# A change to a kernel

A Trainium2 kernel in raw Bass. Each change is traced through the code before it is run; then its result is given, and at the end why.

## The inputs

From the reference program:

~~~python
D_MODEL = 1024
BATCH = 1
SEQ = 256
DEPTH = 2
N_MIXERS = 2
N_CONV = (DEPTH + 1) // 2
N_ATTN = DEPTH // 2
CONV_WIDTH = 31
N_HEADS = 8
HEAD_DIM = D_MODEL // (2 * N_HEADS)
V_DIM = 2 * HEAD_DIM
Q_BLOCK = 128
NUM_BUCKETS = 32
MAX_EXACT = NUM_BUCKETS // 2
MAX_DISTANCE = 128
D_FF = int(math.ceil(8 * D_MODEL / 3 / 256) * 256)
PLE_DIM = 256
EPS = 1e-6
DEPTH_2 = 1
CHUNK = 64
SGU_BLOCK = 128
D_A = 1024
A_GROUPS = 8
A_GROUP_DIM = D_A // A_GROUPS
D_B = 1024
POOL_WINDOWS = (2, 4, 8, 16)
B_GROUPS = len(POOL_WINDOWS)
B_GROUP_DIM = D_B // B_GROUPS
D_C = 1024
CONV_WIDTH_2 = 3
N_BRANCH = 3
SPLIT_SIZES = (D_A, D_A, D_A, D_B, D_B, D_C, D_C, D_C, D_C, N_BRANCH * D_MODEL)
N_IN = sum(SPLIT_SIZES)
SPLIT_OFFSETS = tuple(int(o) for o in np.cumsum(SPLIT_SIZES)[:-1])
RMS_EPS = 1e-6
LN_EPS = 1e-5
_drawn_inputs = setup_inputs
def setup_inputs(seed=0):
    out = dict(first_inputs(seed))
    for name, value in second_inputs(seed + 1).items():
        if name != "x":
            out[name + "_2"] = value
    return out
def setup_inputs(seed=0):
    import zlib
    import numpy as np
    out = dict(_drawn_inputs(seed))
    spreads = {}
    factors = {'conv_b_pw1': 3.064,
     'conv_ln_b': 3.394,
     'attn_q_norm_g': 2.681,
     'attn_k_norm_g': 2.743,
     'attn_lambda_k2': 4.135,
     'ple_norm_g': 5.14,
     'sgu_ln_g_2': 8.0,
     'sgu_ln_b_2': 48.807,
     'sgu_b_2': 8.0,
     'pool_b_2': 8.0,
     'pool_scale_2': 3.62,
     'conv_b_2': 50.073,
     'attn_lambda_k1': 2.856}
    for name, (base, spread) in spreads.items():
        noise = np.random.default_rng([zlib.crc32(name.encode()), seed]).standard_normal(out[name].shape)
        drawn = base * np.exp(spread * noise) if base else spread * noise
        out[name] = __import__('jax').numpy.asarray(drawn.astype(out[name].dtype))
    for name, factor in factors.items():
        out[name] = (out[name] * factor).astype(out[name].dtype)
    return out
~~~

## The kernel

This version passes the check below. Parts that the changes do not touch are left out, as marked.

~~~python
import math
from contextlib import ExitStack
import numpy as np
import concourse.bass as bass
from concourse import mybir
F32 = mybir.dt.float32
F32R = mybir.dt.float32r
I32 = mybir.dt.int32
ALU = mybir.AluOpType
ACT = mybir.ActivationFunctionType
AX = mybir.AxisListType.X
P = 128
SEQ, D = 256, 1024
TT = SEQ // P
KB = D // P
# ... lines 16 to 21 left out
EPS = 1e-6
# ... lines 23 to 25 left out
WINDOWS = (2, 4, 8, 16)
HALF = 2048
RAW, SPLIT = 4, 3
# ... lines 29 to 34 stand in the diff
          ("wout", 4)]
G, NPIECE = {}, 0
for _name, _n in STREAM:
    G[_name] = NPIECE
# ... lines 39 to 54 left out
LANE, QUADS, ROUNDS = 32, 4, 8
SPREAD = 4 * (ROUNDS - 1) + SEQ
HELD_PIECE = 13
def build(nc, ws, x_tok, p_feat, par, rows, lam_rows, rel, onehot, sgu_w, pool_m, toep, u_scr, out):
    ctx = ExitStack()
    with ctx:
        def sb(name, shape, dt=F32):
            return ctx.enter_context(nc.sbuf_tensor(name, shape, dt))
        def sem(name):
            return ctx.enter_context(nc.semaphore(name))
        raw = sb("raw", [P, RAW, HALF])
        w_hi = sb("w_hi", [P, SPLIT, HALF], F32R)
        w_lo = sb("w_lo", [P, SPLIT, HALF], F32R)
        h = sb("h", [P, TT, D])
        x_hi = sb("x_hi", [P, KB, SEQ], F32R)
        x_lo = sb("x_lo", [P, KB, SEQ], F32R)
        z_hi = sb("z_hi", [P, KB, SEQ], F32R)
        z_lo = sb("z_lo", [P, KB, SEQ], F32R)
        prm = sb("prm", [P, PCOLS])
        ident = sb("ident", [P, P])
        ones = sb("ones", [P, P])
        st = sb("st", [P, 96])
        st2 = sb("st2", [P, 64])
# ... lines 78 to 84 left out
        banks = [ctx.enter_context(nc.psum_tensor(f"bank{b}", [P, 512], F32)) for b in range(8)]
# ... lines 86 to 94 left out
        v_f = view(0, KB, SEQ)
        x_s = view(4336, TT, D)
        inv_d = view(11760, P)
# ... lines 98 to 102 left out
        slot = {f: f if f < CONV_PE else CONV_PE + (f - CONV_PE) % 3 for f in range(KB)}
        y = view(4336, KB, SEQ)
        sq = view(6384, KB, SEQ)
        sq_x = view(6384, TT, D)
        row_b2 = view(8432, D)
        p_t0 = view(9456, 2, SEQ)
# ... lines 109 to 114 stand in the diff
        silu_t = view(1024, 2, 256)
        hid = view(1536, 2, 256)
        gate_t = view(2048, 2, 512)
        prod_t = view(3072, 2, 512)
        junk = view(4096, D)
# ... lines 120 to 132 left out
        av = view(2048, TT, D)
# ... lines 134 to 140 left out
        final_row = view(14336, D)
        pm = view(15360, 4, 384)
        junk_v = view(10240, TT, D)
        junk_f = view(8192, D)
# ... lines 145 to 158 left out
        hi_done, lo_done, w_used = sem("hi_done"), sem("lo_done"), sem("w_used")
        pe_filled = sem("pe_filled")
        bank_free = [sem(f"bank_free{b}") for b in range(8)]
        dve_step, pool_step = sem("dve_step"), sem("pool_step")
        ev = {}
        def S(name):
            if name not in ev:
                ev[name] = sem(name)
            return ev[name]
        def lo_ready(eng, g):
            if g in POOL_LO:
                eng.wait_ge(S("lo_pool"), POOL_LO.index(g) + 1)
            else:
                eng.wait_ge(lo_done, g + 1 - len([p for p in POOL_LO if p < g]))
        def col(name, i=0, n=1):
            return prm[:, PCOL[name] + i:PCOL[name] + i + n]
# ... lines 175 to 179 left out
        def _(sp):
            for t in range(TT):
                sp.dma_start(h[:, t, :], x_tok[t * P:(t + 1) * P, :]).then_inc(S(f"ld_h{t}"), 16)
            for g in range(NPIECE):
                if g >= RAW:
                    lo_ready(sp, g - RAW)
# ... lines 186 to 195 stand in the diff
        @block.tensor
        def _(pe):
            released = [None] * 8
            frees = [0] * 8
            count = {"filled": 0, "gain": 0}
            def begin(b):
                if released[b]:
                    pe.wait_ge(*released[b])
            def end(key, b, ins, piece=None, release=None):
                if release is None:
                    frees[b] += 1
                    release = (bank_free[b], frees[b])
                if piece is None:
                    ins.then_inc(pe_filled, 1)
                    count["filled"] += 1
                    filled[key] = (pe_filled, count["filled"], b, release)
                else:
                    ins.then_inc(w_used, 1)
                    filled[key] = (w_used, piece + 1, b, release)
                released[b] = release
            def mm3(dst, s_hi, s_lo, m_hi, m_lo, first, last):
                pe.matmul(dst, s_hi, m_hi, start=first, stop=False)
                pe.matmul(dst, s_hi, m_lo, start=False, stop=False)
                return pe.matmul(dst, s_lo, m_hi, start=False, stop=last)
            def tok(ap, k, t):
                return ap[:, k, t * P:(t + 1) * P]
# ... lines 222 to 228 stand in the diff
                    for t in range(TT):
                        b = t
                        if ready:
                            ready(a, t)
# ... lines 233 to 240 stand in the diff
                        if a == 1:
                            end((key, t), b, ins, g0 + 1 if t == 1 else None, release(t) if release else None)
                        elif t == 1:
                            ins.then_inc(w_used, 1)
                        for step in hooks.get((a, t), ()):
                            step()
                    if a == 0 and between:
                        between()
            def transpose_job(key, src, wait, gain, direct=False):
# ... lines 250 to 261 left out
            def h_release(m, n):
                return lambda t: (S("h_done"), 4 * m + 2 * n + t + 1)
# ... lines 264 to 269 left out
            def ready_from(m):
                def ready(a, t):
# ... lines 272 to 303 left out
            def ffn(layer, m):
# ... lines 305 to 342 left out
                for i in range(GU):
                    token_chunk(("gu", layer, i), g0 + gu_at(i), x_hi, x_lo, ready=ready_from(m) if i == 0 else None,
                                release=lambda t: (S("hidden"), 2 * (GU * layer + i) + t + 1),
                                between=(lambda: hidden_job(i - 1)) if i else None,
                                hooks=later(m, 1) if i == 0 else {})
# ... lines 348 to 350 left out
            def ple(layer, m):
                g0 = G[f"ple{layer}"]
                token_chunk(("ple", layer, 0), g0, x_hi, x_lo, ready=ready_from(m), hooks=later(m, 1))
                token_chunk(("ple", layer, 1), g0 + 2, x_hi, x_lo, between=lambda: h_jobs(m + 1, 0))
            def keep_warm(times, b):
                begin(b)
                for _ in range(times):
                    pe.transpose(banks[b][:, 0:P], ident[:, :], ident[:, :])
# ... lines 359 to 371 left out
            def pw1(f):
                q = PW_AT[f]
                feature_piece(("pw1", f), G["pw1"] + q, (0, 1, 4, 7)[q % 4], (S("u"), q + 1),
                              ready=(lambda n: wait_job(("x", n, 0), ("x", n, 1))) if q == 0 else None)
# ... lines 376 to 402 left out
            pe.matmul(banks[0][:, 0:SEQ], inv_d, y_part, start=True, stop=False)
# ... lines 404 to 408 left out
            pe.wait_ge(S("p_split"), 1)
            lo_ready(pe, G["proj0"])
# ... lines 411 to 436 stand in the diff
            def logits(hd):
                def go():
                    j, b0 = hd % 4, 4 + 2 * (hd % 2)
                    for c in range(2):
                        begin(b0 + c)
                        r = slice(c * HD, (c + 1) * HD)
                        pe.matmul(banks[b0 + c][:, 0:SEQ], q_f[r, j, P:SEQ], k_f[r, j, :], start=True, stop=True)
                        ins = pe.matmul(banks[b0 + c][:, SEQ:384], q_f[r, j, 0:P], k_f[r, j, 0:P], start=True, stop=True)
# ... lines 445 to 485 left out
            token_chunk(("q", 1), g + 4, x_hi, x_lo,
                        hooks={(0, 1): [qk_jobs(0, 0)], (1, 0): [qk_jobs(0, 1)], (1, 1): [group_logits(0), logits(1)]})
            token_chunk(("k", 1), g + 6, x_hi, x_lo,
                        hooks={(0, 0): [logits(2)], (0, 1): [weights(0)], (1, 0): [logits(3)]})
            token_chunk(("v", 0), g + 8, x_hi, x_lo, release=lambda t: (S("v_copied"), t + 1),
                        hooks={(0, 0): [weights(1)], (0, 1): [qk_jobs(1, 0)], (1, 0): [weights(2)]})
            token_chunk(("v", 1), g + 10, x_hi, x_lo, release=lambda t: (S("v_copied"), t + 3),
                        hooks={(0, 0): [qk_jobs(1, 1)], (0, 1): [group_logits(4), logits(5)],
# ... lines 494 to 596 left out
        def take(eng, key):
            s, v, b, _ = filled[key]
            eng.wait_ge(s, v)
            return banks[b], bank_free[b]
# ... lines 601 to 603 left out
        def _(pool):
            n = [0]
            def link(ins):
                n[0] += 1
                ins.then_inc(pool_step, 1)
                pool.wait_ge(pool_step, n[0])
# ... lines 610 to 654 left out
            pool.tensor_tensor(y_part, y_part, y[:, 2, :], ALU.add).then_inc(S("y_part"), 1)
# ... lines 656 to 659 left out
            for n_ in range(2):
                for t in range(TT):
                    c = slice(n_ * 512, (n_ + 1) * 512)
                    pool.tensor_tensor(h[:, t, c], h[:, t, c], row_b2[:, c], ALU.add).then_inc(S("h_biased"), 1)
# ... lines 664 to 669 stand in the diff
            pool.wait_ge(S("toep_out"), 16)
            pool.dma_start(toep_t[:, :, 0:SEQ], bass.AP(toep.tensor, P - 1, [[383, P], [P * 384, HEADS], [1, SEQ]])) \
# ... lines 672 to 678 stand in the diff
                link(pool.tensor_scalar(st2[:, c], st[:, 48 + 8 * n_:56 + 8 * n_], 1.0 / P, EPS, ALU.mult, ALU.add))
                pool.tensor_tensor(st2[:, c], st2[:, c], st2[:, 56:57].to_broadcast([P, 8]), ALU.pow).then_inc(S("o_r"), 1)
# ... lines 681 to 689 stand in the diff
            pool.wait_ge(S("sgu_ready"), 2)
            pool.dma_start(pool_row, bcast(rows, 3, 2)).then_inc(S("ld_pool"), 16)
            for t in range(TT):
                for q in range(2):
# ... lines 694 to 703 stand in the diff
            def feed(to):
                while fed[0] <= min(to, NPIECE - 1):
                    g = fed[0]
                    act.wait_ge(raw_loaded[g % RAW], 16 * (g // RAW + 1))
                    if g >= SPLIT:
                        act.wait_ge(w_used, g - SPLIT + 1)
                    act.activation(w_hi[:, g % SPLIT, :], raw[:, g % RAW, :], ACT.Copy).then_inc(hi_done, 1)
                    fed[0] += 1
            def ahead(g):
                feed(g + SPLIT - 1)
# ... lines 714 to 718 left out
            def split_hi(key, dst, k0, w):
                freed(act, ("tr",) + key)
                src = stage[:, job_no[key] % 2, :].rearrange("p (k c) -> p k c", k=4)
                act.activation(dst[:, k0:k0 + 4, w], src, ACT.Copy).then_inc(S("t_hi"), 1)
            def h_split(m, n):
                for t in range(TT):
                    split_hi((m, n, t), x_hi, 4 * n, slice(t * P, (t + 1) * P))
            def scaled_hi(m, n, t, gname):
                bank, _ = take(act, ("tr", m, n, t))
                for k in range(4):
                    ins = act.activation(x_hi[:, 4 * n + k, t * P:(t + 1) * P], bank[:, k * P:(k + 1) * P], ACT.Copy,
                                         scale=col(gname, 4 * n + k))
# ... lines 731 to 742 stand in the diff
                act.activation(dst[:, k0:k0 + 4, w], src, ACT.Copy).then_inc(S("t_hi"), 1)
            def ffn(layer, m, gname):
                g0 = G[f"ffn{layer}"]
                def hidden_hi(i):
                    bank, _ = take(act, ("tr", "hid", layer, i))
                    k0 = (2 * i) % KB
                    act.activation(z_hi[:, k0:k0 + 2, :], bank[:, :].rearrange("p (k s) -> p k s", k=2),
                                   ACT.Copy).then_inc(S("t_hi"), 1)
                for i in range(GU):
# ... lines 752 to 756 left out
                    else:
                        act.wait_ge(S("r_done"), m + 1)
                    for t in range(TT):
# ... lines 760 to 762 left out
                        act.activation(silu_t[:, t, :], bank[:, 0:256], ACT.Silu,
                                       scale=st2[:, 2 * m + t:2 * m + t + 1]).then_inc(S("silu"), 1)
# ... lines 765 to 780 left out
            def ple(layer, m):
                g0 = G[f"ple{layer}"]
                for n in range(2):
                    ahead(g0 + 2 * n)
                    if n:
                        h_split(m + 1, 0)
                        h_stats(m + 1, 0)
                    ahead(g0 + 2 * n + 1)
                    for t in range(TT):
                        bank, free = take(act, (("ple", layer, n), t))
                        if n == 0 and t == 0:
                            act.wait_ge(S("r_done"), m + 1)
                        if n:
                            act.wait_ge(S("gate_used"), 4 * layer + t + 1)
# ... lines 795 to 801 stand in the diff
            def proj_copy(layer):
                for t in range(TT):
                    for n in range(2):
                        bank, free = take(act, ("proj", layer, t, n))
                        act.activation(pp[:, t, n * 512:(n + 1) * 512], bank[:, :], ACT.Copy).then_inc(free, 1)
# ... lines 807 to 813 left out
            act.activation(x_s[:, 0, :], h[:, 0, :], ACT.Copy, scale=st2[:, 48:49]).then_inc(S("x_scaled"), 1)
# ... lines 815 to 821 left out
            def sigmoid(f):
# ... lines 823 to 826 left out
                act.activation(sig[:, q % 2, :], bank[:, SEQ:2 * SEQ], ACT.Sigmoid, bias=col("b_g", f)).then_inc(S("sig"), 1)
# ... lines 828 to 872 left out
            for f in range(4):
                act.wait_ge(S("centred"), f + 1)
                act.activation(sq[:, 2 * f:2 * f + 2, :], y[:, 2 * f:2 * f + 2, :], ACT.Square).then_inc(S("y_sq"), 1)
            table(ACT.Silu)
# ... lines 877 to 891 stand in the diff
                act.activation(pp[:, t, n_ * 512:(n_ + 1) * 512], bank[:, :], ACT.Copy).then_inc(free, 1)
            ahead(G["pw2"] + 2)
            ahead(G["pw2"] + 3)
            h_split(0, 0)
            h_stats(0, 0)
            h_stats(0, 1)
            h_split(0, 1)
# ... lines 899 to 902 left out
            act.activation(st[:, 90:92], st[:, 88:90], ACT.Exp).then_inc(S("lam_exp"), 1)
            p_split(1)
            act.wait_ge(S("r_done"), 3)
            act.wait_ge(S("attn_small"), 3)
            g = G["qkv"]
            def qk_evac(hg, i):
                for t in range(TT):
# ... lines 910 to 912 left out
                    act.activation(qk_t[:, i, t, :], bank[:, :], ACT.Copy, scale=st2[:, 4 + t:5 + t]).then_inc(free, 1)
                for t in range(TT):
# ... lines 915 to 917 left out
                    act.activation(sq_t[:, t, :], qk_t[:, i, t, :], ACT.Square).then_inc(S("qk_sq"), 1)
            def qk_features(hg, i):
                for t in range(TT):
# ... lines 921 to 923 left out
                    act.activation((q_f, k_f)[i][:, :, t * P:(t + 1) * P],
                                   bank[:, :].rearrange("p (j s) -> p j s", j=4), ACT.Copy,
                                   scale=st[:, 92 + i:93 + i]).then_inc(free, 1)
            def exps(hd):
                act.wait_ge(S("lg_read"), 2 * hd + 2)
                v, c0 = lg[hd % 2], 4 * (hd % 2)
                for lo, w, c in ((0, SEQ, 2), (SEQ, SEQ, 3), (2 * SEQ, P, 0), (2 * SEQ + P, P, 1)):
                    ins = act.activation(v[:, lo:lo + w], v[:, lo:lo + w], ACT.Exp, scale=-1.0,
                                         bias=st[:, 64 + c0 + c:65 + c0 + c], accum_out=st[:, 72 + c0 + c:73 + c0 + c])
# ... lines 933 to 941 left out
            def o_squares(pair):
                freed(act, ("pv", pair))
                for j in range(4):
# ... lines 945 to 947 left out
                    act.activation(sq_o[:, j % 2, :], oo[:, t, hd * P:(hd + 1) * P], ACT.Square,
                                   accum_out=st[:, 48 + 8 * (hd // 4) + 4 * t + hd % 4:
# ... lines 950 to 1000 left out
            h_split(3, 0)
            h_stats(3, 0)
            h_stats(3, 1)
            table(ACT.Silu)
# ... lines 1005 to 1011 stand in the diff
                for n in range(2):
                    ahead(G[name] + 2 * n + 1)
                    for t in range(TT):
# ... lines 1015 to 1017 left out
                        act.activation(dst[:, t, n * 512:(n + 1) * 512], bank[:, :], func, scale=st2[:, 10 + t:11 + t],
# ... lines 1019 to 1023 left out
            for t in range(TT):
                act.activation(junk_v[:, t, :], av[:, t, :], ACT.Square, bias=st[:, 20 + t:21 + t],
                               accum_out=st[:, 22 + t:23 + t]).then_inc(S("v_var"), 1)
            evac("au", ACT.Gelu_apprx_tanh, au)
            evac("az", ACT.Silu, az)
            for n in range(2):
# ... lines 1030 to 1034 left out
                for t in range(TT):
                    bank, free = take(act, (("ga", n), t))
                    act.activation(gate[:, t, n * 512:(n + 1) * 512], bank[:, :], ACT.Sigmoid,
                                   scale=st2[:, 10 + t:11 + t]).then_inc(free, 1)
# ... lines 1039 to 1042 left out
            for n in range(2):
# ... lines 1044 to 1049 left out
                for t in range(TT):
# ... lines 1051 to 1053 left out
                    act.activation(az[:, t, n * 512:(n + 1) * 512], bank[:, :], ACT.Silu,
                                   scale=st2[:, 10 + t:11 + t]).then_inc(free, 1)
            ahead(G["poolw"])
            for n in range(2):
# ... lines 1058 to 1062 left out
                for t in range(TT):
                    bank, free = take(act, (("gb", n), t))
                    freed(act, (("wa", n), t))
                    act.activation(gate[:, t, n * 512:(n + 1) * 512], bank[:, :], ACT.Sigmoid,
                                   scale=st2[:, 10 + t:11 + t]).then_inc(free, 1)
# ... lines 1068 to 1071 left out
            for j in range(KB):
# ... lines 1073 to 1078 left out
                act.activation(c_h[:, s, :], bank[:, 0:SEQ], ACT.Copy).then_inc(S("c_hc"), 1)
                ahead(g + 1)
                act.wait_ge(S("c_zr"), j + 1)
                act.activation(c_s[:, s, :], c_z[:, s, :], ACT.Silu).then_inc(S("c_silu"), 1)
                act.wait_ge(S("yc"), j + 1)
                act.activation(z_hi[:, j, :], c_f[:, s, :], ACT.Copy).then_inc(S("yc_hi"), 1)
            for n in range(2):
                ahead(G["gc"] + 2 * n + 1)
                for t in range(TT):
                    bank, free = take(act, (("gc", n), t))
                    freed(act, (("wb", n), t))
                    act.activation(gate[:, t, n * 512:(n + 1) * 512], bank[:, :], ACT.Sigmoid,
                                   scale=st2[:, 10 + t:11 + t]).then_inc(free, 1)
            ahead(G["wc"] + 2)
            for t in range(TT):
                plain_hi(("merged", 0, t), x_hi, 0, slice(t * P, (t + 1) * P))
            ahead(G["wc"] + 3)
            for t in range(TT):
# ... lines 1097 to 1106 stand in the diff
            n = [0]
            def link(ins):
                n[0] += 1
                ins.then_inc(dve_step, 1)
                dve.wait_ge(dve_step, n[0])
            def feed(to):
                while fed[0] <= min(to, NPIECE - 1):
                    g = fed[0]
                    fed[0] += 1
                    if g in POOL_LO:
                        continue
                    dve.wait_ge(hi_done, g + 1)
                    dve.tensor_tensor(w_lo[:, g % SPLIT, :], raw[:, g % RAW, :], w_hi[:, g % SPLIT, :].bitcast(F32),
                                      ALU.subtract).then_inc(lo_done, 1)
            def ahead(g):
                feed(g + SPLIT - 1)
            def rsqrt(src, v, yy, tmp, scale, eps, done, fill={}):
                if not isinstance(src, list):
                    src, v, yy, tmp = [src], [v], [yy], [tmp]
                ts, tt, stt = dve.tensor_scalar, dve.tensor_tensor, dve.scalar_tensor_tensor
                steps = [lambda i: ts(v[i], src[i], scale, eps, ALU.mult, ALU.add),
                         lambda i: ts(yy[i].bitcast(I32), v[i].bitcast(I32), 1, None, ALU.logical_shift_right),
                         lambda i: ts(yy[i].bitcast(I32), yy[i].bitcast(I32), -1.0, float(0x5F3759DF), ALU.mult, ALU.add)]
                steps += [lambda i: tt(tmp[i], yy[i], yy[i], ALU.mult),
                          lambda i: stt(out=tmp[i], in0=v[i], scalar=-0.5, in1=tmp[i], op0=ALU.mult, op1=ALU.mult),
                          lambda i: stt(out=yy[i], in0=tmp[i], scalar=1.5, in1=yy[i], op0=ALU.add, op1=ALU.mult)] * 3
                at = [0] * len(src)
                for j, step in enumerate(steps):
                    for i in range(len(src)):
                        if j:
                            dve.wait_ge(dve_step, at[i])
                        ins = step(i)
                        if j == len(steps) - 1 and i == len(src) - 1:
                            ins.then_inc(done, 1)
                        else:
                            n[0] += 1
                            at[i] = n[0]
                            ins.then_inc(dve_step, 1)
                    if j in fill:
                        fill[j]()
                if len(src) > 1:
                    dve.wait_ge(dve_step, n[0])
# ... lines 1149 to 1151 left out
            def gain_block(key, gain):
# ... lines 1153 to 1156 left out
                dve.tensor_tensor(stage[:, s, :].rearrange("p (k c) -> p k c", k=4),
                                  bank[:, :].rearrange("p (k c) -> p k c", k=4),
                                  gain.unsqueeze(2).to_broadcast([P, 4, P]), ALU.mult).then_inc(free, 1)
# ... lines 1160 to 1167 left out
            def scaled_lo(m, n, t, gname):
# ... lines 1169 to 1172 left out
                for k in range(4):
                    w = slice(t * P, (t + 1) * P)
                    ins = dve.scalar_tensor_tensor(out=x_lo[:, 4 * n + k, w], in0=bank[:, k * P:(k + 1) * P],
                                                   scalar=col(gname, 4 * n + k), in1=x_hi[:, 4 * n + k, w].bitcast(F32),
                                                   op0=ALU.mult, op1=ALU.subtract)
                ins.then_inc(S("x_split"), 1)
            def h_split(m, n, gname):
                for t in range(TT):
                    gain_block((m, n, t), col(gname, 4 * n, 4))
                    if n and m in BY_TILE:
# ... lines 1183 to 1197 stand in the diff
                dve.wait_ge(S("t_hi"), hi_count[0])
                dve.tensor_tensor(lo[:, k0:k0 + 4, w], bank[:, :].rearrange("p (k c) -> p k c", k=4),
                                  hi[:, k0:k0 + 4, w].bitcast(F32), ALU.subtract).then_inc(free, 1)
            def ffn(layer, m, gname):
                g0 = G[f"ffn{layer}"]
                def hidden_lo(i):
# ... lines 1204 to 1207 left out
                    dve.tensor_tensor(z_lo[:, k0:k0 + 2, :], bank[:, :].rearrange("p (k s) -> p k s", k=2),
                                      z_hi[:, k0:k0 + 2, :].bitcast(F32), ALU.subtract).then_inc(free, 1)
                dve.wait_ge(S("r_done"), m + 1)
# ... lines 1211 to 1228 left out
                ahead(g0 + 32)
                add_h(("ffn", layer, 0, 0), 0, 0)
                add_h(("ffn", layer, 0, 1), 0, 1)
                scaled_lo(m + 1, 0, 0, gname)
                add_h(("ffn", layer, 1, 0), 1, 0)
                scaled_lo(m + 1, 0, 1, gname)
                add_h(("ffn", layer, 1, 1), 1, 1)
# ... lines 1236 to 1242 stand in the diff
                dve.tensor_tensor(hs, hs, bank[:, :], ALU.add).then_inc(S("h_done"), 1)
            def ple(layer, m, gname):
                g0 = G[f"ple{layer}"]
                for n in range(2):
                    ahead(g0 + 2 * n)
                    if n:
                        h_split(m + 1, 0, gname)
                    ahead(g0 + 2 * n + 1)
                    for t in range(TT):
                        freed(dve, (("ple", layer, n), t))
                        c = slice(n * 512, (n + 1) * 512)
                        dve.tensor_tensor(prod_t[:, t, :], gate_t[:, t, :], pp[:, t, c], ALU.mult).then_inc(S("gate_used"), 1)
# ... lines 1255 to 1261 stand in the diff
                dve.tensor_tensor(z_lo[:, KB - 2:KB, :], p_t1[:, :, :] if layer else p_t0, z_hi[:, KB - 2:KB, :].bitcast(F32),
                                  ALU.subtract).then_inc(S("p_split"), 1)
            dve.wait_ge(S("consts"), 1)
            dve.tensor_reduce(lanes, ident[:, :].rearrange("p (s c) -> p c s", s=QUADS), AX, ALU.add).then_inc(S("lanes"), 1)
# ... lines 1266 to 1268 left out
            dve.tensor_scalar(x_s[:, 1, :], h[:, 1, :], st2[:, 49:50], None, ALU.mult).then_inc(S("x_scaled_1"), 1)
# ... lines 1270 to 1280 left out
            def gated(f):
# ... lines 1282 to 1286 left out
                dve.scalar_tensor_tensor(out=u_pad[:, slot[f], TAPS - 1:TAPS - 1 + SEQ], in0=bank[:, 0:SEQ], scalar=col("b_a", f),
                                         in1=sig[:, q % 2, :], op0=ALU.add, op1=ALU.mult).then_inc(S("u"), 1)
            def taps_on_vector(f, side):
# ... lines 1290 to 1294 left out
                for tap in range(TAPS):
# ... lines 1296 to 1302 left out
                    else:
                        dve.wait_ge(dve_step, last[c])
                        ins = dve.scalar_tensor_tensor(out=y_odd[:, f % 2, :] if tap == TAPS - 2 else sums[c], in0=shifted, scalar=w, in1=sums[c],
# ... lines 1306 to 1310 left out
                dve.tensor_tensor(y[:, f, :], sums[0], y_odd[:, f % 2, :], ALU.add).then_inc(S("conv"), 1)
# ... lines 1312 to 1322 left out
            dve.wait_ge(S("conv_pe"), KB - CONV_PE)
            dve.wait_ge(S("conv"), CONV_PE)
            for i in range(4):
                k = slice(2 * i, 2 * i + 2)
# ... lines 1327 to 1332 stand in the diff
            dve.wait_ge(S("y_r"), 1)
            for t in range(TT):
                dve.tensor_scalar(y_diag[:, t, :], ident[:, :], st[:, 84 + t:85 + t], None, ALU.mult).then_inc(S("y_diag"), 1)
# ... lines 1336 to 1358 stand in the diff
                add_h((("pw2", 0), t), 0, t)
            ahead(G["pw2"] + 2)
            h_split(0, 0, "ffn_g0")
            dve.wait_ge(S("h_biased"), 4)
# ... lines 1363 to 1369 stand in the diff
            dve.tensor_reduce(st[:, 88:90], lam_t[:, 0:4:2, :], AX, ALU.add).then_inc(S("lam_sum"), 1)
            dve.tensor_scalar(st[:, 92:93], col("q_g"), HD ** -0.5, None, ALU.mult).then_inc(S("attn_small"), 1)
            dve.tensor_scalar(st[:, 93:94], col("k_g"), 1.0, None, ALU.mult).then_inc(S("attn_small"), 1)
            dve.tensor_scalar(st[:, 95:96], col("sub_g"), 1.0 - LAMBDA_INIT, None, ALU.mult).then_inc(S("attn_small"), 1)
# ... lines 1374 to 1487 left out
            ahead(G["wo"] + 2)
            h_split(3, 0, "ffn_g1")
# ... lines 1490 to 1496 stand in the diff
            for n_ in range(2):
                for t in range(TT):
                    freed(dve, (("av", n_), t))
            link(dve.tensor_tensor(st[:, 20:22], st[:, 16:20:2], st[:, 17:20:2], ALU.add))
            dve.tensor_scalar(st[:, 20:22], st[:, 20:22], -1.0 / D, None, ALU.mult).then_inc(S("v_mean"), 1)
# ... lines 1502 to 1507 left out
            for t in range(TT):
# ... lines 1509 to 1511 left out
                dve.tensor_tensor(av[:, t, :], av[:, t, :], ln_row[:, 1, :], ALU.add).then_inc(S("sgu_ready"), 1)
                if t:
                    ahead(G["au"] + 1)
            for t in range(TT):
                dve.tensor_scalar(diag[:, t, :], ident[:, :], st2[:, 10 + t:11 + t], None, ALU.mult).then_inc(S("diag"), 1)
# ... lines 1517 to 1522 left out
            for n_ in range(2):
                for t in range(TT):
                    bank, free = take(dve, ("mixed", t, n_))
                    freed(dve, (("au", n_), t))
                    for j in range(4):
                        gi = 4 * n_ + j
                        c = slice(gi * P, (gi + 1) * P)
                        ins = dve.scalar_tensor_tensor(out=au[:, t, c], in0=bank[:, j * P:(j + 1) * P],
# ... lines 1531 to 1597 left out
            for j in range(KB):
# ... lines 1599 to 1621 left out
                dve.tensor_tensor(z_lo[:, j, :], c_f[:, s, :], z_hi[:, j, :].bitcast(F32), ALU.subtract) \
                   .then_inc(S("yc_split"), 1)
            ahead(G["gc"] + 3)
            merge("wc", "gc", "merged")
            dve.wait_ge(S("ld_final"), 16)
            def out_part(n_, t):
# ... lines 1628 to 1634 stand in the diff
            ahead(G["wout"] + 3)
            out_part(1, 0)
# ... lines 1637 to 1643 stand in the diff
    large = 16 + (np.log(f / np.float32(16)) / np.float32(math.log(128 / 16)) * np.float32(16)).astype(np.int32)
    return np.where(n < 16, n, np.minimum(large, NBUCKET - 1))
def constants():
# ... lines 1647 to 1660 left out
def kernel(**inputs):
# ... lines 1662 to 1677 left out
    for l in range(2):
        ws[G[f"proj{l}"]] = rows_cols(a["ple_w_proj"][l], 0, 2, slice(0, D))
        chunks(f"ple{l}", a["ple_w_gate"][l])
        g0 = G[f"ffn{l}"]
        both = np.stack([a["ffn_w_gate"][l].reshape(D, GU, 256), a["ffn_w_up"][l].reshape(D, GU, 256)], 2)             .reshape(D, GU * 512)
# ... lines 1683 to 1697 left out
        for k, (one, two) in enumerate([(5, 7), (6, 8)]):
# ... lines 1699 to 1752 left out
~~~

## The check

Each version is built for the chip and then run in the instruction-level simulator with its race detector on. The run must end, and the outputs must be finite and agree with the reference within bounds. A version can fail by a data race, a semaphore race, a deadlock, NaN or inf, wrong values, a read of memory that it has not written, or a refusal by the build. The simulator fills memory that was never written with NaN and refuses most reads of bytes that still belong to an earlier tile. The race detector takes semaphore waits and drains, with what follows from them, as order. Queue order serves between TensorE's matmuls and transposes, except in the row-tile case below; on another engine it does not order a compute instruction's write after an earlier compute instruction's read, whatever the distance. It also counts as data races, when nothing orders them, two engines on one PSUM bank and 32-partition quadrant, reads included; two matmuls from different row tiles of one tiling mode into one bank and quadrant; and two Pool instructions in which different Q7 cores both read or both write the same 16 partitions, the cores being counted from each operand's start partition. A wait on an engine's compute instruction covers its earlier compute instructions. Most reads of SBUF or PSUM bytes last written under another tensor's name are refused, padding included.

## Change 1, to the kernel above

~~~diff
--- before.py
+++ after.py
@@ -29,6 +29,7 @@
 GU = DFF // 256
 DIRECT = (1, 4)
 BY_TILE = (2, 5)
+BLOCKS = ((0, 1), (1, 2), (2, 4), (4, 6), (6, 8))
 STREAM = [("pw1", 8), ("proj0", 1), ("pw2", 4), ("ffn0", 33), ("ple0", 4), ("qkv", 12), ("proj1", 1),
           ("wo", 4), ("ffn1", 33), ("ple1", 4), ("av", 4), ("au", 4), ("az", 4), ("ga", 4), ("wa", 4),
           ("bp", 4), ("bz", 4), ("poolw", 1), ("gb", 4), ("wb", 4), ("cc", 16), ("gc", 4), ("wc", 4),
@@ -109,6 +110,8 @@
         sig = view(10480, 2, SEQ)
         wide = view(10992, 3, SEQ)
         y_part = wide[:, 0, :]
+        y_sums = wide[:, 1, :]
+        one_32nd = st[:, 86:87]
         y_diag = wide[:, 2, :].rearrange("p (t c) -> p t c", t=TT)
         pp = view(15616, TT, D)
         stage = view(0, 2, 512)
@@ -186,10 +189,12 @@
                 if g == HELD_PIECE:
                     sp.wait_ge(S("ld_u0"), 128)
                 sp.dma_start(raw[:, g % RAW, :], ws[g]).then_inc(raw_loaded[g % RAW], 16)
-            for t in range(TT):
-                sp.wait_ge(S(f"out_ready_{t}"), 1)
-                sp.dma_start(out[t * P:(t + 1) * P, :], av[:, t, :]).then_inc(S("stored"), 16)
-            sp.wait_ge(S("stored"), 16 * TT)
+            for n_ in range(2):
+                sp.wait_ge(S("out_ready_0"), n_ + 1)
+                sp.dma_start(out[0:P, n_ * 512:(n_ + 1) * 512], av[:, 0, n_ * 512:(n_ + 1) * 512]).then_inc(S("stored"), 16)
+            sp.wait_ge(S("out_left"), 1)
+            sp.dma_start(out[P:2 * P, 0:512], av[:, 1, 0:512]).then_inc(S("stored"), 16)
+            sp.wait_ge(S("stored"), 64)
         def bcast(src, i, n=1):
             return bass.AP(src.tensor, i * D, [[0, P], [D, n], [1, D]]) if n > 1 else \
                 bass.AP(src.tensor, i * D, [[0, P], [1, D]])
@@ -222,7 +227,7 @@
             def wait_job(*keys):
                 for key in keys:
                     pe.wait_ge(*jobs[key])
-            def token_chunk(key, g0, a_hi, a_lo, ready=None, between=None, release=None, hooks={}, each=None):
+            def token_chunk(key, g0, a_hi, a_lo, ready=None, between=None, release=None, hooks={}):
                 for a in range(2):
                     lo_ready(pe, g0 + a)
                     s = (g0 + a) % SPLIT
@@ -233,8 +238,6 @@
                         if a == 0:
                             begin(b)
                         for k in range(4):
-                            if each and t == 0:
-                                each(4 * a + k)
                             c = slice(k * 512, (k + 1) * 512)
                             ins = mm3(banks[b][:, :], tok(a_hi, 4 * a + k, t), tok(a_lo, 4 * a + k, t),
                                       w_hi[:, s, c], w_lo[:, s, c], a == 0 and k == 0, a == 1 and k == 3)
@@ -411,26 +414,48 @@
             for n in range(2):
                 projection_part(0, G["proj0"], (1, 4)[n], 0, n)
             begin(7)
-            begin(3)
             for f in range(KB):
                 pe.wait_ge(S("y_sq"), f // 2 + 1)
-                for t, b in enumerate((7, 3)):
-                    ins = pe.matmul(banks[b][:, 0:1], sq[:, f, t * P:(t + 1) * P], inv_d[:, 0:1],
-                                    start=f == 0, stop=f == KB - 1)
-                    if f == KB - 1:
-                        end(("var", t), b, ins, release=(S("y_var"), t + 1))
+                j = f % QUADS
+                ins = pe.matmul(banks[7][j * LANE:(j + 1) * LANE, 0:SEQ], inv_d[:, 0:LANE], sq[:, f, :],
+                                start=f < QUADS, stop=f >= QUADS)
+            end("squares", 7, ins, release=(S("y_sums"), 1))
+            pe.wait_ge(S("y_sums"), 1)
+            pe.wait_ge(S("one_32nd"), 1)
+            begin(3)
+            begin(2)
+            for t, b in enumerate((3, 2)):
+                end(("var", t), b, pe.matmul(banks[b][:, 0:1], y_sums[:, t * P:(t + 1) * P], one_32nd, start=True, stop=True),
+                    release=(S("y_var"), t + 1))
             projection_part(0, G["proj0"], 5, 1, 0)
-            begin(2)
+            begin(3)
             pe.wait_ge(S("y_diag"), 2)
             for t in range(TT):
-                ins = pe.matmul(banks[2][:, t * P:(t + 1) * P], ones[:, :], y_diag[:, t, :], start=True, stop=True)
-            end("y_row", 2, ins, release=(S("scaled"), 4))
+                ins = pe.matmul(banks[3][:, t * P:(t + 1) * P], ones[:, :], y_diag[:, t, :], start=True, stop=True)
+            end("y_row", 3, ins, release=(S("scaled"), len(BLOCKS)))
             projection_part(0, G["proj0"], 6, 1, 1)
-            keep_warm(14, 7)
+            keep_warm(6, 7)
             def z_ready(k):
-                if k % 2 == 0:
-                    pe.wait_ge(S("v_split"), k // 2 + 1)
-            token_chunk(("pw2", 0), G["pw2"], z_hi, z_lo, each=z_ready, release=h_release(0, 0))
+                for i, (f0, f1) in enumerate(BLOCKS):
+                    if k == f0:
+                        pe.wait_ge(S("v_split"), i + 1)
+            def by_feature(key, g0, release):
+                for a in range(2):
+                    lo_ready(pe, g0 + a)
+                    s = (g0 + a) % SPLIT
+                    for k in range(4):
+                        z_ready(4 * a + k)
+                        for t in range(TT):
+                            if a == 0 and k == 0:
+                                begin(t)
+                            c = slice(k * 512, (k + 1) * 512)
+                            ins = mm3(banks[t][:, :], tok(z_hi, 4 * a + k, t), tok(z_lo, 4 * a + k, t),
+                                      w_hi[:, s, c], w_lo[:, s, c], a == 0 and k == 0, a == 1 and k == 3)
+                            if a == 1 and k == 3:
+                                end((key, t), t, ins, g0 + 1 if t == 1 else None, release(t))
+                    if a == 0:
+                        ins.then_inc(w_used, 1)
+            by_feature(("pw2", 0), G["pw2"], h_release(0, 0))
             token_chunk(("pw2", 1), G["pw2"] + 2, z_hi, z_lo, between=lambda: h_jobs(0, 0), release=h_release(0, 1))
             ffn(0, 0)
             ple(0, 1)
@@ -664,6 +689,7 @@
             pool.wait_ge(S("bias_row"), 2)
             pool.wait_ge(S("ld_u0"), 128)
             pool.dma_start(toep, bias_row[:, :].unsqueeze(1).to_broadcast([HEADS, P, 384])).then_inc(S("toep_out"), 16)
+            pool.memset(one_32nd, 1.0 / LANE).then_inc(S("one_32nd"), 1)
             pool.wait_ge(S("y_var"), 2)
             pool.tensor_tensor(st[:, 84:86], st[:, 82:84], st2[:, 56:58], ALU.pow).then_inc(S("y_r"), 1)
             pool.wait_ge(S("h_done"), 4)
@@ -672,7 +698,16 @@
                 .then_inc(S("ld_toep"), 16)
             pool.dma_start(toep_t[:, :, SEQ:384], bass.AP(toep.tensor, 2 * P - 1, [[383, P], [P * 384, HEADS], [1, P]])) \
                 .then_inc(S("ld_toep"), 16)
+            def h_factor(m):
+                pool.wait_ge(S("h_ss"), 4 * m + 4)
+                c = 4 * (m % 2)
+                link(pool.tensor_tensor(st[:, 8:10], st[:, c:c + 2], st[:, c + 2:c + 4], ALU.add))
+                link(pool.tensor_scalar(st2[:, 58:60], st[:, 8:10], 1.0 / D, EPS, ALU.mult, ALU.add))
+                pool.tensor_tensor(st2[:, 2 * m:2 * m + 2], st2[:, 58:60], st2[:, 56:58], ALU.pow).then_inc(S("r_done"), 1)
+            h_factor(0)
             low(G["ffn0"] + 34)
+            h_factor(1)
+            h_factor(2)
             for n_ in range(2):
                 pool.wait_ge(S("o_ss"), 8 * n_ + 8)
                 c = slice(16 + 8 * n_, 24 + 8 * n_)
@@ -681,9 +716,13 @@
             pool.wait_ge(S("h_done"), 16)
             pool.dma_start(ln_row, bcast(rows, 1, 2)).then_inc(S("ld_sgu"), 16)
             pool.dma_start(sgu_t, sgu_w).then_inc(S("ld_sgu"), 16)
+            h_factor(3)
             low(G["ffn1"] + 34)
+            h_factor(4)
+            h_factor(5)
             pool.wait_ge(S("ld_sgu"), 32)
             pool.wait_ge(S("lo_pool"), len(POOL_LO))
+            pool.wait_ge(S("r_done"), 6)
             pool.memset(sgu_t[HD:P, :, 0:HD], 0.0).then_inc(S("sgu_masked"), 1)
             pool.wait_ge(S("h_done"), 24)
             pool.dma_start(pm, pool_m).then_inc(S("ld_pm"), 16)
@@ -694,10 +733,12 @@
                     freed(pool, ("mixed", t, q))
             pool.dma_start(final_row, bcast(rows, 5)).then_inc(S("ld_final"), 16)
             for t in range(TT):
+                pool.wait_ge(S("h_ss"), 25 + t)
+                link(pool.tensor_scalar(st2[:, 58 + t:59 + t], st[:, t:t + 1], D * EPS, None, ALU.add))
+            for t in range(TT):
                 pool.wait_ge(S("h_ss"), 27 + t)
-                link(pool.tensor_tensor(st[:, 8 + t:9 + t], st[:, t:t + 1], st[:, 2 + t:3 + t], ALU.add))
-                link(pool.tensor_scalar(st2[:, 58 + t:59 + t], st[:, 8 + t:9 + t], 1.0 / D, EPS, ALU.mult, ALU.add))
-                pool.tensor_tensor(st2[:, 12 + t:13 + t], st2[:, 58 + t:59 + t], st2[:, 56:57], ALU.pow).then_inc(S("out_r"), 1)
+                link(pool.tensor_tensor(st[:, 8 + t:9 + t], st2[:, 58 + t:59 + t], st[:, 2 + t:3 + t], ALU.add))
+                pool.tensor_tensor(st2[:, 12 + t:13 + t], st[:, 8 + t:9 + t], st2[:, 56:57], ALU.pow).then_inc(S("out_r"), 1)
         @block.scalar
         def _(act):
             fed = [0]
@@ -731,12 +772,14 @@
                 ins.then_inc(S("t_hi"), 1)
             def h_stats(m, n):
                 for t in range(TT):
-                    act.wait_ge(S("h_done"), 4 * m + 2 * n + t + 1)
-                    if 4 * m + 2 * n >= 2:
-                        act.wait_ge(S("h_ss"), 4 * m + 2 * n + t - 1)
-                    act.activation((junk if m < 6 else junk_f)[:, t * 512:(t + 1) * 512], h[:, t, n * 512:(n + 1) * 512],
-                                   ACT.Square, accum_out=st[:, 4 * (m % 2) + 2 * n + t:4 * (m % 2) + 2 * n + t + 1]) \
-                       .then_inc(S("h_ss"), 1)
+                    h_square(m, n, t)
+            def h_square(m, n, t):
+                act.wait_ge(S("h_done"), 4 * m + 2 * n + t + 1)
+                if 4 * m + 2 * n >= 2:
+                    act.wait_ge(S("h_ss"), 4 * m + 2 * n + t - 1)
+                act.activation((junk if m < 6 else junk_f)[:, t * 512:(t + 1) * 512], h[:, t, n * 512:(n + 1) * 512],
+                               ACT.Square, accum_out=st[:, 4 * (m % 2) + 2 * n + t:4 * (m % 2) + 2 * n + t + 1]) \
+                   .then_inc(S("h_ss"), 1)
             def plain_hi(key, dst, k0, w):
                 bank, _ = take(act, ("tr",) + key)
                 src = bank[:, :].rearrange("p (k c) -> p k c", k=4)
@@ -795,7 +838,9 @@
                         act.activation(gate_t[:, t, :], bank[:, :], ACT.Sigmoid,
                                        scale=st2[:, 2 * m + t:2 * m + t + 1]).then_inc(free, 1)
                 h_stats(m + 1, 1)
-                h_split(m + 1, 1)
+                split_hi((m + 1, 1, 0), x_hi, 4, slice(0, P))
+                feed(g0 + 6)
+                split_hi((m + 1, 1, 1), x_hi, 4, slice(P, 2 * P))
             def p_split(layer):
                 act.wait_ge(S(f"ld_p{layer}"), 16)
                 act.activation(z_hi[:, KB - 2:KB, :], p_t1[:, :, :] if layer else p_t0, ACT.Copy).then_inc(S("p_hi"), 1)
@@ -877,15 +922,15 @@
             for t, n_ in ((0, 0), (0, 1)):
                 bank, free = take(act, ("proj", 0, t, n_))
                 act.activation(pp[:, t, n_ * 512:(n_ + 1) * 512], bank[:, :], ACT.Copy).then_inc(free, 1)
-            for f in range(KB):
-                act.wait_ge(S("scaled"), f // 2 + 1)
-                act.activation(v_f[:, f, :], y[:, f, :], ACT.Silu, scale=col("ln_g", f), bias=col("ln_b", f)) \
-                   .then_inc(S("v_act"), 1)
-                if f % 2:
-                    if f == KB - 1:
-                        take(act, ("proj", 0, 1, 1))
-                    act.wait_ge(S("v_act"), f + 1)
-                    act.activation(z_hi[:, f - 1:f + 1, :], v_f[:, f - 1:f + 1, :], ACT.Copy).then_inc(S("v_hi"), 1)
+            for i, (f0, f1) in enumerate(BLOCKS):
+                act.wait_ge(S("scaled"), i + 1)
+                for f in range(f0, f1):
+                    act.activation(v_f[:, f, :], y[:, f, :], ACT.Silu, scale=col("ln_g", f), bias=col("ln_b", f)) \
+                       .then_inc(S("v_act"), 1)
+                if f1 == KB:
+                    take(act, ("proj", 0, 1, 1))
+                act.wait_ge(S("v_act"), f1)
+                act.activation(z_hi[:, f0:f1, :], v_f[:, f0:f1, :], ACT.Copy).then_inc(S("v_hi"), 1)
             feed(G["pw2"] + 2)
             for t, n_ in ((1, 0), (1, 1)):
                 bank, free = take(act, ("proj", 0, t, n_))
@@ -1005,7 +1050,6 @@
             h_split(3, 1)
             ffn(1, 3, "ple_g1")
             ple(1, 4)
-            ahead(G["av"] + 1)
             table(ACT.Gelu_apprx_tanh)
             act.wait_ge(S("r_done"), 6)
             def evac(name, func, dst, extra=None, accum=None, sig=None):
@@ -1097,10 +1141,18 @@
                 plain_hi(("merged", 1, t), x_hi, 4, slice(t * P, (t + 1) * P))
             ahead(NPIECE)
             h_stats(6, 0)
-            h_stats(6, 1)
-            act.wait_ge(S("out_gain"), 3)
-            act.wait_ge(S("out_r"), 1)
-            act.activation(av[:, 0, :], av[:, 0, :], ACT.Copy, scale=st2[:, 12:13]).then_inc(S("out_ready_0"), 1)
+            def out_half(t, n_):
+                act.wait_ge(S("out_gain"), (3, 4)[t])
+                act.wait_ge(S("out_r"), t + 1)
+                c = slice(n_ * 512, (n_ + 1) * 512)
+                act.activation(av[:, t, c], av[:, t, c], ACT.Copy, scale=st2[:, 12 + t:13 + t]).then_inc(S(f"out_ready_{t}"), 1)
+            h_square(6, 1, 0)
+            out_half(0, 0)
+            h_square(6, 1, 1)
+            out_half(0, 1)
+            out_half(1, 1)
+            act.wait_ge(S("out_ready_1"), 1)
+            act.dma_start(out[P:2 * P, 512:D], av[:, 1, 512:D]).then_inc(S("stored"), 16)
         @block.vector
         def _(dve):
             fed = [0]
@@ -1183,15 +1235,6 @@
                         split_lo((m, n, t), x_hi, x_lo, 4 * n, slice(t * P, (t + 1) * P))
                 for t in range(0 if n and m in BY_TILE else TT):
                     split_lo((m, n, t), x_hi, x_lo, 4 * n, slice(t * P, (t + 1) * P))
-            def h_factor(m, fill={}):
-                dve.wait_ge(S("h_ss"), 4 * m + 4)
-                c = 4 * (m % 2)
-                link(dve.tensor_tensor(st[:, 8:10], st[:, c:c + 2], st[:, c + 2:c + 4], ALU.add))
-                c = slice(2 * m, 2 * m + 2)
-                rsqrt(st[:, 8:10], st2[:, 60:62], st2[:, c], st2[:, 62:64], 1.0 / D, EPS, S("r_done"),
-                      fill)
-            def h_split_factor(m, gname):
-                h_factor(m, {9: lambda: h_split(m, 1, gname)})
             def plain_lo(key, hi, lo, k0, w):
                 bank, free = take(dve, ("tr",) + key)
                 hi_count[0] += 1
@@ -1236,7 +1279,6 @@
                 feed(g0 + 35)
                 scaled_lo(m + 1, 1, 0, gname)
                 scaled_lo(m + 1, 1, 1, gname)
-                h_factor(m + 1)
             def add_h(key, n, t):
                 bank, free = take(dve, key)
                 hs = h[:, t, n * 512:(n + 1) * 512]
@@ -1255,7 +1297,6 @@
                         dve.wait_ge(S("gate_used"), 4 * layer + 2 * n + t + 1)
                         dve.tensor_tensor(h[:, t, c], h[:, t, c], prod_t[:, t, :], ALU.add).then_inc(S("h_done"), 1)
                 h_split(m + 1, 1, gname)
-                h_factor(m + 1)
                 feed(g0 + 6)
             def p_split(layer):
                 dve.wait_ge(S("p_hi"), layer + 1)
@@ -1327,6 +1368,8 @@
                 dve.tensor_tensor(y[:, k, :], y[:, k, :], bank[:, 0:SEQ].unsqueeze(1).to_broadcast([P, 2, SEQ]),
                                   ALU.subtract).then_inc(S("centred"), 1)
             feed(9)
+            bank, free = take(dve, "squares")
+            dve.tensor_copy(y_sums, bank[:, 0:SEQ]).then_inc(S("y_sums"), 1)
             for t in range(TT):
                 bank, free = take(dve, ("var", t))
                 dve.tensor_scalar(st[:, 82 + t:83 + t], bank[:, 0:1], 1.0, EPS, ALU.mult, ALU.add).then_inc(S("y_var"), 1)
@@ -1336,23 +1379,24 @@
             row, free = take(dve, "y_row")
             dve.wait_ge(S("centred"), 4)
             def scaled(i):
-                k = slice(2 * i, 2 * i + 2)
-                dve.tensor_tensor(y[:, k, :], y[:, k, :], row[:, 0:SEQ].unsqueeze(1).to_broadcast([P, 2, SEQ]), ALU.mult) \
+                k = slice(*BLOCKS[i])
+                dve.tensor_tensor(y[:, k, :], y[:, k, :],
+                                  row[:, 0:SEQ].unsqueeze(1).to_broadcast([P, BLOCKS[i][1] - BLOCKS[i][0], SEQ]), ALU.mult) \
                    .then_inc(S("scaled"), 1)
             def v_split(i):
-                k = slice(2 * i, 2 * i + 2)
-                dve.wait_ge(S("v_act"), 2 * i + 2)
+                k = slice(*BLOCKS[i])
+                dve.wait_ge(S("v_act"), BLOCKS[i][1])
                 dve.wait_ge(S("v_hi"), i + 1)
                 dve.tensor_tensor(z_lo[:, k, :], v_f[:, k, :], z_hi[:, k, :].bitcast(F32), ALU.subtract) \
                    .then_inc(S("v_split"), 1)
-            scaled(0)
-            scaled(1)
-            scaled(2)
+            for i in range(3):
+                scaled(i)
             v_split(0)
             scaled(3)
             v_split(1)
-            v_split(2)
-            v_split(3)
+            scaled(4)
+            for i in range(2, len(BLOCKS)):
+                v_split(i)
             ahead(G["pw2"] + 1)
             dve.wait_ge(S("h_biased"), 2)
             for t in range(TT):
@@ -1363,7 +1407,7 @@
             for t in range(TT):
                 add_h((("pw2", 1), t), 1, t)
             ahead(G["pw2"] + 3)
-            h_split_factor(0, "ffn_g0")
+            h_split(0, 1, "ffn_g0")
             ffn(0, 0, "ple_g0")
             dve.wait_ge(S("ld_lam"), 16)
             link(dve.tensor_tensor(lam_t[:, 0:4:2, :], lam_t[:, 0:4:2, :], lam_t[:, 1:4:2, :], ALU.mult))
@@ -1490,7 +1534,7 @@
             for t in range(TT):
                 add_h((("wo", 1), t), 1, t)
             ahead(G["wo"] + 3)
-            h_split_factor(3, "ffn_g1")
+            h_split(3, 1, "ffn_g1")
             ffn(1, 3, "ple_g1")
             ple(1, 4, "norm_g2")
             ahead(G["av"] + 3)
@@ -1628,7 +1672,8 @@
                 add_h((("wout", n_), t), n_, t)
                 c = slice(n_ * 512, (n_ + 1) * 512)
                 dve.wait_ge(S("h_done"), 24 + 2 * n_ + t + 1)
-                dve.tensor_tensor(av[:, t, c], h[:, t, c], final_row[:, c], ALU.mult).then_inc(S("out_gain"), 1)
+                dve.scalar_tensor_tensor(out=av[:, t, c], in0=h[:, t, c], scalar=32.0, in1=final_row[:, c],
+                                         op0=ALU.mult, op1=ALU.mult).then_inc(S("out_gain"), 1)
             ahead(G["wout"] + 1)
             for t in range(TT):
                 out_part(0, t)
@@ -1637,7 +1682,7 @@
             out_part(1, 1)
             dve.wait_ge(S("out_r"), 2)
             dve.wait_ge(S("out_gain"), 4)
-            dve.tensor_scalar(av[:, 1, :], av[:, 1, :], st2[:, 13:14], None, ALU.mult).then_inc(S("out_ready_1"), 1)
+            dve.tensor_scalar(av[:, 1, 0:512], av[:, 1, 0:512], st2[:, 13:14], None, ALU.mult).then_inc(S("out_left"), 1)
 def bucket(dist):
     n = np.maximum(dist, 0)
     f = np.maximum(n, 1).astype(np.float32)
~~~

### Trace

1. Inventory.
 - Constants: `BLOCKS`, five feature ranges. Views: `y_sums = wide[:, 1, :]`, `one_32nd = st[:, 86:87]`.
 - SP: three stores of `out` pieces; waits `out_ready_0`, `out_left`, `stored` 64.
 - PE: `each` dropped; squares in bank 7 by quadrant; variance in banks 3 and 2; `y_row` in bank 3; `by_feature` for pw2 chunk 0 in banks 0 and 1.
 - Pool: memset of `one_32nd`; `h_factor(0..5)` through st 8:10 and st2 58:60; new final factor.
 - ACT: `h_square`; `feed(g0 + 6)` between two `split_hi`; silu by blocks; `ahead(av+1)` dropped; `out_half` and one DMA.
 - DVE: `h_factor` removed; `y_sums` copy; blocks in `scaled` and `v_split`; gain times 32; last scaling halved.

2. Squares. For f=0..3 each matmul starts quadrant j=f with `start=True`; f=4..7 accumulate in the same quadrant. Does a later start clear an earlier group? The Trainium skill's PSUM page bounds the clear to bank × quadrants written, so quadrant 1's start leaves quadrant 0 alone. M=32, output partitions 0, 32, 64, 96, K=128: different column tiles, one row tile. All 128 partitions of `banks[7][:, 0:256]` are written before the copy, whose `take` waits on the last matmul.

3. Value of the variance. Each of the 32 rows of quadrant j holds the sum of squares for features j and j+4 times `inv_d`. The second matmul has stationary `y_sums[:, 128 tokens]` and moving `one_32nd` [128,1]: 32 equal rows × 1/32, summed over four quadrants, gives the old variance by token in column 0. PE waits `y_sums` 1 and `one_32nd` 1, so both operands are written first.

4. Can the memset come too late and deadlock? Pool must pass `bias_row` 2 and `ld_u0` 128 first. Formerly these stood before `y_r`, which DVE awaits immediately after `y_var`. Between the new wait and the old dependence PE had only variance matmuls and `projection_part` 5, ACT only the silu table load and proj copies. No printed producer of `bias_row` lies in that gap.

5. Any earlier users of `wide[:, 1]` would be in left-out lines. Pool's last printed work on `wide` is `y_part`, which signals PE, whose mean matmul feeds DVE's `centred`. The DVE copy follows that chain, so earlier Pool work is covered. Nothing printed contradicts the place.

6. Banks. var 0 in bank 3 releases at `y_var` 1; var 1 in bank 2 at `y_var` 2. `begin(3)` for `y_row` waits for 1, after DVE read bank 3. `y_row` releases at `scaled` 5 = len(BLOCKS), the last DVE read. `keep_warm(6, 7)` waits `y_sums` 1. Projections use 1, 4, 5, 6. No shared bank.

7. Blocks by hand. DVE: scaled 1,2,3; v_split(0) needs v_act 1 and v_hi 1; scaled 4; v_split(1) needs v_act 2; scaled 5; then v_act 4, 6, 8. ACT block i needs scaled i+1. No cycle. The projection operand lies in z planes 6 and 7; only block (6,8) overwrites them, after `take(act, ("proj", 0, 1, 1))`, and v_split(4) follows v_hi 5. PE waits at k=0,1,2,4,6 for 1..5, covering every plane.

8. `by_feature`: `w_used` rises once after a=0 on the last matmul (k=3, t=1), and once at a=1, t=1 with value g0+2, as piece numbering demands. t=0 goes through `pe_filled`. Keys become `(("pw2", 0), t)`, matching `add_h`. Interleaved groups stand in separate banks.

9. Pool `h_factor`. Does a write meet an unordered earlier read? Its first link writes st 8:10 after the previous second link was waited. The second writes st2 58:60, read by the previous pow; the first link's wait, on an instruction after that pow, covers it. The final loop follows `r_done` 6. Accumulators st 0:8 are rewritten at m+2, and ACT waits `r_done` m+1 in stage m, at 1, 2, 3 … 6 in turn.

10. Removed DVE waits. DVE's `h_ss` wait also protected `h` against DVE adds. In ffn `dve.wait_ge(S("r_done"), m + 1)` remains, and Pool passes `h_ss` 4m+4 before it. In ple, `freed(dve, ...)` follows ACT's gate, queued behind the squares, and a wait on it covers them. DVE's `diag` reads st2 10:12 written by Pool: `freed(dve, (("av", n_), t))` waits on ACT evacuations made after `r_done` 6. The DVE attention reads are left out; its `qk` inputs from ACT follow `r_done` 3.

11. Deadlock in Pool order? `h_factor(1)` stands behind `low(G["ffn0"] + 34)`, which wants hi of ple piece 1. ACT's `ahead(g0)` in ple feeds up to ple piece 2 before its `r_done` 2 wait, so low finishes. The same holds for `h_factor(4)`. `h_factor(0)` and `h_factor(3)` need only stats finished before their ffn. Six increments replace six.

12. `feed(g0 + 6)` between splits: wants `w_used` g0+4, meaning ple's last piece used, and raw g0+6, meaning lo of g0+2. DVE did `ahead(g0+3)` before `h_split(m+1, 1)`, so it does not depend on the waiting `split_lo`. Pieces g0+4 and g0+5 are already fed for PE. The dropped `ahead(av+1)` recurs as the first `evac` call.

13. Output. (ss + D·eps)^-0.5 × 32 equals (ss/D + eps)^-0.5, since 32² = 1024. st[t] comes from `h_ss` 25+t, st[2+t] from 27+t, both awaited. `out_half(0,0)` needs out_gain 3 and out_r 1, which needs `h_ss` 27 from the preceding `h_square(6,1,0)`; `h_square(6,1,1)` needs only `h_done` 28 and `h_ss` 26. Then out_r 2 opens `out_half(1,1)` and the DVE half. ACT and DVE touch disjoint halves of av[:,1].

14. Stores: row tile 0 halves at `out_ready_0` 1 and 2 (both ACT, in order), tile 1 left at `out_left`, tile 1 right issued by ACT after `out_ready_1`. `stored` totals 16 × 4 = 64, so its wait needs every increment. The four regions cover `out` without overlap.

15. Weighing: no printed line produces a failure. The riskiest new access is the DVE write of `y_sums` into `wide[:, 1]`, closed by the `y_part`–PE–`centred` chain; next is Pool's ownership of the factors, closed by the `r_done` waits. Residual risk lies in left-out users of st2 58:60, st 86 and `wide`. The forecast is a pass.

Verdict before the run: it passes the check (chance of passing: 80 in 100).

### Result

The version passed the check. It also gave the right result on a Trainium2 chip.

## Why change 1 passed

A near version failed with a data race:

~~~text
RaceCondition: Serialization hazard (Pool instruction with Q7 core 4 writing SBUF partitions 64-79 then Pool instruction with Q7 core 0 writing SBUF partitions 64-79): the earlier instruction is Pool instruction #70 and engine Pool is only synchronized with Pool instructions through #69 when the current instruction issues; two Q7 cores both reading, or both writing, the same 16 SBUF partitions at the same time can corrupt data and hang the Pool engine (seen on trn2 hardware). Make the Pool engine wait for the earlier instruction's completion before it issues the current one.
Earlier instruction:
[cut]
~~~

From that version to this one:

~~~diff
--- before.py
+++ after.py
@@ -429,9 +429,9 @@
                     release=(S("y_var"), t + 1))
             projection_part(0, G["proj0"], 5, 1, 0)
-            begin(0)
+            begin(3)
             pe.wait_ge(S("y_diag"), 2)
             for t in range(TT):
-                ins = pe.matmul(banks[0][:, t * P:(t + 1) * P], ones[:, :], y_diag[:, t, :], start=True, stop=True)
-            end("y_row", 0, ins, release=(S("scaled"), len(BLOCKS)))
+                ins = pe.matmul(banks[3][:, t * P:(t + 1) * P], ones[:, :], y_diag[:, t, :], start=True, stop=True)
+            end("y_row", 3, ins, release=(S("scaled"), len(BLOCKS)))
             projection_part(0, G["proj0"], 6, 1, 1)
             keep_warm(6, 7)
@@ -723,4 +723,5 @@
             pool.wait_ge(S("ld_sgu"), 32)
             pool.wait_ge(S("lo_pool"), len(POOL_LO))
+            pool.wait_ge(S("r_done"), 6)
             pool.memset(sgu_t[HD:P, :, 0:HD], 0.0).then_inc(S("sgu_masked"), 1)
             pool.wait_ge(S("h_done"), 24)
~~~

The most fragile place is the move of `h_factor` onto Pool. `h_factor(5)` ends in a full-width `ALU.pow` that only does `.then_inc(S("r_done"), 1)`; unlike the two instructions before it, it has no `link` wait. The next Pool compute instruction is `pool.memset(sgu_t[HD:P, :, 0:HD], 0.0)`, which starts at partition 64. Cores are counted from the operand's start, so core 0 writes partitions 64-79 there, while in the full-width pow core 4 writes them. The overlap of cores is a hazard even though the buffers differ.

`pool.wait_ge(S("r_done"), 6)` closes it: each of the six calls gives one increment, so 6 includes the last pow. The near version lacked this line. Its message names core 4 then core 0 on partitions 64-79, with Pool synchronized only through #69. Likely #70 is that pow and #69 the linked `tensor_scalar` before it, since the printed message does not name the pair. The bank 0 to 3 change for `y_row` does not bear on a Pool message.

In the earlier kernel the compute before the memset was `low(...)`, whose end `lo_pool` at `len(POOL_LO)` covered. The deciding rule comes from the check's description and the message; the Trainium skill separately says consecutive Pool instructions are no barrier between cores.

The trace in hindsight. The outcome was reached without its real risk. Step 9 checked `st` and `st2` bytes and used "`r_done` 6" only to order the final loop, never asking which Q7 cores write partitions 64-79; step 15 then put the risk on `y_sums` and on factor ownership. Recounted: six factor calls, `w_used` g0+4 for `feed(g0 + 6)`, `stored` 16 × 4 = 64, and `h_ss` 26 for the last square all hold. Steps 4, 5 and 10 rested partly on left-out lines (producer of `bias_row`, users of `wide`, attention reads); step 11 also took the body of `low` as given. The pass settles these doubts for the simulated run, and the separate chip run gave the right result.

To carry over. When compute work moves onto Pool, check each neighbour whose operand starts at another partition: if different Q7 cores both read or both write the same 16 partitions, a wait or an explicit drain must cover the last, unlinked instruction, even where the buffers are disjoint.
